# A change to a kernel

A Trainium2 kernel in raw Bass. Each change is traced through the code before it is run; then its result is given, and at the end why.

## The inputs

From the reference program:

~~~python
D_MODEL = 1024
BATCH = 1
SEQ = 512
DEPTH = 1
DEC_BATCH = 1
DEC_SEQ = 512
PAST_LEN = 128
GRID_W = 64
QBLK = 128
D_PLE = 256
EPS = 1e-6
H_A = 4
DH_A = 64
W_A = H_A * 2 * DH_A
H_B = 8
KV_B = 2
REP_B = H_B // KV_B
DH_B = 64
W_B = H_B * DH_B
ROPE_THETA = 10000.0
H_C = 8
DH_C = 64
W_C = H_C * DH_C
NA_ROWS = 8
NA_COLS = 16
T5_BUCKETS = 32
T5_MAX_DIST = 128
IN_SIZES = (
    2 * H_A * DH_A, 2 * H_A * DH_A, W_A, W_A,
    W_B, KV_B * DH_B, KV_B * DH_B, W_B,
    W_C, W_C, W_C, W_C,
    3 * D_MODEL,
)
IN_W = sum(IN_SIZES)
kernel_name = "hybrid_diff_gqa_natten_encoder"
_drawn_inputs = setup_inputs
def setup_inputs(seed: int = 0) -> dict:
    key = jax.random.key(seed)
    ks = jax.random.split(key, 20)
    f32 = jnp.float32
    def nrm(k, shape, scale):
        return jax.random.normal(k, shape, f32) * scale
    return {
        "x_prompt": nrm(ks[0], (BATCH, SEQ, D_MODEL), 1.0),
        "x_sample": nrm(ks[1], (DEC_BATCH, DEC_SEQ, D_MODEL), 1.0),
        "p_prompt": nrm(ks[2], (DEPTH, BATCH, SEQ, D_PLE), 1.0),
        "p_sample": nrm(ks[3], (DEPTH, DEC_BATCH, DEC_SEQ, D_PLE), 1.0),
        "t5_table": nrm(ks[4], (T5_BUCKETS, 2 * H_A), 0.2),
        "pre_norm_g": 1.0 + nrm(ks[5], (DEPTH, D_MODEL), 0.1),
        "w_in": nrm(ks[6], (DEPTH, D_MODEL, IN_W), D_MODEL ** -0.5),
        "lambda_qk": nrm(ks[7], (DEPTH, 4, DH_A), 0.1),
        "subln_g": 1.0 + nrm(ks[8], (DEPTH, 2 * DH_A), 0.1),
        "q_norm_g": 1.0 + nrm(ks[9], (DEPTH, DH_B), 0.1),
        "k_norm_g": 1.0 + nrm(ks[10], (DEPTH, DH_B), 0.1),
        "na_rpb": nrm(ks[11], (DEPTH, H_C, 2 * NA_ROWS - 1, 2 * NA_COLS - 1), 0.2),
        "w_branch_a": nrm(ks[12], (DEPTH, W_A, D_MODEL), W_A ** -0.5),
        "w_branch_b": nrm(ks[13], (DEPTH, W_B, D_MODEL), W_B ** -0.5),
        "w_branch_c": nrm(ks[14], (DEPTH, W_C, D_MODEL), W_C ** -0.5),
        "w_out": nrm(ks[15], (DEPTH, D_MODEL, D_MODEL), D_MODEL ** -0.5),
        "post_norm_g": 1.0 + nrm(ks[16], (DEPTH, D_MODEL), 0.1),
        "w_ple_proj": nrm(ks[17], (DEPTH, D_PLE, D_MODEL), D_PLE ** -0.5),
        "w_ple_gate": nrm(ks[18], (DEPTH, D_MODEL, D_MODEL), D_MODEL ** -0.5),
    }
def setup_inputs(seed=0):
    import zlib
    import numpy as np
    out = dict(_drawn_inputs(seed))
    spreads = {}
    factors = {'q_norm_g': 8.0, 'k_norm_g': 8.0, 'na_rpb': 3.795}
    for name, (base, spread) in spreads.items():
        noise = np.random.default_rng([zlib.crc32(name.encode()), seed]).standard_normal(out[name].shape)
        drawn = base * np.exp(spread * noise) if base else spread * noise
        out[name] = __import__('jax').numpy.asarray(drawn.astype(out[name].dtype))
    for name, factor in factors.items():
        out[name] = (out[name] * factor).astype(out[name].dtype)
    return out
~~~

## The kernel

This version passes the check below. Parts that the changes do not touch are left out, as marked.

~~~python
import concourse.bass as bass
from concourse import mybir
from contextlib import ExitStack
F32 = mybir.dt.float32
F32R = mybir.dt.float32r
ALU = mybir.AluOpType
ACT = mybir.ActivationFunctionType
AX = mybir.AxisListType
P = 128
D = 1024
KC = D // P
TOK = 1024
TILES = TOK // P
GROUPS = 2
SEQ = TOK // GROUPS
# ... lines 16 to 19 left out
HD = 64
UNITS = 4
D_PLE = 256
T5 = 32
REL = 2 * SEQ - 1
ZW = 16 * 6 + 64 * 7 + 16
WIN = (ROWS - 1) * GRID_W + 48
NBIAS = 7 * P
EPS = 1e-6
LAMBDA_INIT = 0.2
SCALE = HD ** -0.5
NEG = -3.0e38
LEAD = 8
# ... lines 33 to 45 left out
N_A = 0
# ... lines 47 to 58 left out
def build_program(nc, w_qkvg_a, w_qg_b, w_qkvg_c, w_gates, w_branch, w_out, w_pg, w_pe,
# ... lines 60 to 62 left out
    with ExitStack() as ctx:
        def sb(name, shape, dt=F32):
            return ctx.enter_context(nc.sbuf_tensor(name, shape, dt))
        def sem(name):
            return ctx.enter_context(nc.semaphore(name))
        h_hi = sb("h_hi", [P, KC, TOK], F32R)
        h_lo = sb("h_lo", [P, KC, TOK], F32R)
# ... lines 70 to 73 left out
        q_hi = sb("q_hi", [P, TOK], F32R)
        q_lo = sb("q_lo", [P, TOK], F32R)
        k_hi = sb("k_hi", [P, TOK], F32R)
        k_lo = sb("k_lo", [P, TOK], F32R)
        v_hi = sb("v_hi", [P, TILES, 3 * HD], F32R)
        v_lo = sb("v_lo", [P, TILES, 3 * HD], F32R)
        vg = sb("vg", [P, TOK])
# ... lines 81 to 83 left out
        tables = sb("tables", [P, 2 * NBIAS + ZW])
        stage = sb("stage", [P, 2, TOK])
        ident = sb("ident", [P, P])
# ... lines 87 to 90 left out
        ps = ctx.enter_context(nc.psum_tensor("ps", [P, 8, 512], F32))
        bias = tables[:, 0:2 * NBIAS].rearrange("p (e n) -> p e n", e=2)
        bias_a = [bias] + [m[:, 2 * i:2 * i + 2, :, :].rearrange("p t k q -> p (t k q)")[:, 0:2 * NBIAS]
                           .rearrange("p (e n) -> p e n", e=2) for i in range(1, UNITS)]
        raw = tables[:, 2 * NBIAS:]
        rope_tab = tables[:, 0:1280]
        rope_buf = tables[:, 1280:1280 + TOK]
        lambda_in = tables[:, 256:256 + 4 * HD]
        neg_half = small[:, 0:1]
        lam = small[:, 1:2]
        subg = small[:, 2:3]
        ones2 = small[:, 4:6]
        lam_sum = small[:, 6:8]
        lam_exp = small[:, 8:10]
        x_ss = small[:, 16:24]
        x_rstd = small[:, 24:32]
        a_ss = small[:, 32:64]
# ... lines 108 to 114 stand in the diff
        f_saved = sem("t5_bias_in_sbuf")
        f_stored = sem("t5_bias_in_dram")
        raw_in = sem("raw_bias_in")
        raw_used = sem("raw_bias_spread")
# ... lines 119 to 121 left out
        w_ready = sem("w_split")
        block_done = sem("block_done")
        half_done = sem("half_block_done")
        qa_hi_done = sem("a_q_hi_done")
        qa_ready = sem("a_q_split")
        ka_hi_done = sem("a_k_hi_done")
        ka_ready = sem("a_k_split")
        va_plain = sem("a_v_plain_saved")
        va_turned = sem("a_v_turned")
        va_hi_done = sem("a_v_hi_done")
        va_ready = sem("a_v_split")
        ga_tanh = sem("a_gate_tanh_done")
        ga_ready = sem("a_gate_ready")
        first_plain = sem("first_b_plain_saved")
# ... lines 136 to 142 stand in the diff
        h_hi_done = sem("h_hi_done")
        h_ready = sem("h_split")
        q_hi_done = sem("q_hi_done")
        q_ready = sem("q_split")
# ... lines 147 to 157 left out
        rope_turned = sem("rope_turned")
        rope_in = sem("rope_tables_in")
        v_zeroed = sem("v_zeroed")
        scores = sem("scores_done")
# ... lines 162 to 166 left out
        p_turned = sem("probs_turned")
        p0_turned = sem("probs_half0_turned")
# ... lines 169 to 172 left out
        mixed = sem("values_mixed")
# ... lines 174 to 198 left out
        out_w_split = sem("w_out_split")
        first_hi_done = sem("first_mt_hi_done")
        first_ready = sem("first_mt_split")
# ... lines 202 to 217 left out
        banks = lambda b: ps[:, b:b + 2, :].rearrange("p b n -> p (b n)")
        flat = lambda t: t[:, :, :].rearrange("p a n -> p (a n)")
        x_row = lambda t: m[:, t, :, :].rearrange("p k q -> p (k q)")
# ... lines 221 to 225 left out
        lhs = [(q_hi, q_lo), (k_hi, k_lo)]
        pg_parts = [(y_hi, y_lo), (h_hi[:, 0:4, :].rearrange("p a n -> p (a n)"),
                                   h_lo[:, 0:4, :].rearrange("p a n -> p (a n)"))]
        p_hi, p_lo = flat(v_hi), flat(v_lo)
        x2t = [(hi[:, :], lo[:, :]) for hi, lo in lhs] + [(h_hi[:, k, :], h_lo[:, k, :]) for k in range(4, KC)]
        p_raw = y[:, 2:4, :].rearrange("p a n -> p (a n)")
        o_tile = lambda c: y[:, c, 0:512]
        e_tile = lambda c: vg[:, c * 512:(c + 1) * 512]
# ... lines 234 to 239 stand in the diff
        ones_sq = x_row(1)[:, SEQ:SEQ + P]
        first_k, first_q, first_v = x_row(2), x_row(3), x_row(4)
        first_side = x_row(6)
        RAW_ROW = [2 * NBIAS + ZW, P]
# ... lines 244 to 292 left out
            def done(self, eng, instruction):
                instruction.then_inc(self.counter, 1)
                self.n += 1
                eng.wait_ge(self.counter, self.base + self.n)
# ... lines 297 to 304 left out
        def _(sp):
            def load_w(n, slot, src):
                sp.wait_ge(w_ready, LEAD + n - 1)
                sp.dma_start(stage[:, slot, 0:src.shape[-1]], src).then_inc(w_in_slot[slot], 16)
            def one(blocks, i):
                return blocks[bass.ds(i, 1)].rearrange("a p n -> (a p) n")
            def load_merge_start(b):
                for f in range(2):
                    load_w(N_MERGE[b] + f, (N_MERGE[b] + f) % 2, w_gates[b * KC + f])
            def load_merge_rest(b):
                n = N_MERGE[b]
                with sp.Fori(0, KC - 2) as f:
                    load_w(n + 2 + 2 * f, n % 2, one(w_branch, b * KC + f))
                    load_w(n + 3 + 2 * f, (n + 1) % 2, one(w_gates, b * KC + 2 + f))
                for f in range(2):
                    load_w(n + 14 + f, (n + f) % 2, w_branch[b * KC + 6 + f])
            def load_rope(gain, swapped):
                sp.dma_start(rope_tab[:, 0:512], rope_cos).then_inc(rope_in, 16)
# ... lines 323 to 341 stand in the diff
            for c in range(2):
                sp.sem_inc(o_stored[c], LEAD)
            def load_raw(i):
                for part in range(2):
# ... lines 346 to 349 left out
            for n in range(2, 4):
                load_w(N_A + n, n % 2, w_qkvg_a[N_A + n])
            for i in range(1, UNITS + 1):
                for k in range(2):
                    load_w(N_A + 4 * i + k, k, w_qkvg_a[4 * i + k])
# ... lines 355 to 372 left out
            def load_raw_c(i):
                sp.wait_ge(rope_turned, LEAD + UNITS + 1)
# ... lines 375 to 399 left out
            sp.wait_ge(out_w_split, LEAD + EARLY)
            sp.dma_start(vg[:, :], post_g.broadcast_to([P, D])).then_inc(g_in, 16)
            for c in range(2):
                sp.dma_start(y[:, c, :], x_tok[c]).then_inc(xr_in[c], 16)
# ... lines 404 to 406 left out
            with sp.Fori(1, TILES // 2) as i:
                for c in range(2):
                    load_w(N_PG[0] + 2 * i + c, c, one(w_pg, 2 * i + c))
                    sp.wait_ge(x2_ready, LEAD + 2 * i + c - 1)
                    sp.dma_start(y[:, c, :], one(x_tok, 2 * i + c)).then_inc(xr_in[c], 16)
# ... lines 412 to 419 left out
            for e in range(len(EMBEDS)):
                if 1 <= e < KC // 2:
                    for c in range(2):
                        load_w(N_PG[1] + 2 * e + c, c, w_pg[KC + 2 * e + c])
# ... lines 424 to 427 left out
        def _(pool):
            steps = Steps(pool_step)
            def inv_sqrt(dst, src, signal):
                n = src.shape[-1]
                nc.gpsimd.tensor_tensor(dst, src, neg_half.broadcast_to([P, n]), ALU.pow).then_inc(signal, 1)
# ... lines 433 to 441 stand in the diff
                hi = w_hi[:, slot, 0:width] if hi is None else hi
                nc.gpsimd.tensor_tensor(dst, stage[:, slot, 0:width], f32(hi), ALU.subtract).then_inc(w_ready, 1)
            def split_merge(b, chunks):
                n, slot = N_MERGE[b], N_MERGE[b] % 2
                with pool.Fori(chunks.start, chunks.stop) as f:
                    split_w(n + 3 + 2 * f, 1 - slot)
                    split_w(n + 4 + 2 * f, slot, width=512)
            def spread_bias(i):
                if i == 1:
                    pool.wait_ge(x_turned, LEAD + TILES)
# ... lines 452 to 458 left out
                    pool.wait_ge(raw_used, LEAD + 2 * i + part + 1)
                pool.sem_inc(bias_ready, 1)
            def y_rstd(c):
# ... lines 462 to 468 stand in the diff
            for i in range(UNITS):
                n = N_A + 4 * i + 4
                split_w(n, 0)
# ... lines 472 to 480 left out
            inv_sqrt(head_rstd, head_ss, head_pow)
            pool.wait_ge(mixed, LEAD + 2 * UNITS)
            nc.gpsimd.memset(f32(v_hi[:, :, HD:2 * HD]), 0.0)
            nc.gpsimd.memset(f32(v_lo[:, :, HD:2 * HD]), 0.0).then_inc(v_zeroed, 1)
            y_rstd(2 * UNITS - 1)
            def finish_rope(n, side):
# ... lines 487 to 493 left out
                nc.gpsimd.tensor_tensor(heads, heads, rstd, ALU.mult).then_inc(roped, 1)
# ... lines 495 to 556 left out
            def out_tile(i, c, last):
                cols = bass.ds((2 * i + c) * 512, 512)
                split_w(N_PG[0] + 2 * i + c, c, dst=y_lo[:, cols], width=512, hi=y_hi[:, cols])
                if last:
                    for k in range(2):
                        split_w(N_PE + k, k, dst=w_lo[:, k, :])
                pool.wait_ge(r_var, LEAD + 2 * i + c + 1)
                inv_sqrt(x_rstd[:, c:c + 1], x_ss[:, c:c + 1], r_pow)
# ... lines 565 to 569 left out
            for k in range(KC):
                cols = slice(k * 512, (k + 1) * 512)
                split_w(N_PG[1] + k, k % 2, dst=pg_parts[1][1][:, cols], width=512, hi=pg_parts[1][0][:, cols])
        @block.tensor
# ... lines 574 to 580 stand in the diff
            pe.sem_inc(block_done, LEAD + N_MERGE[0])
            def project_part(slot, bank, k, first, last):
                for part, (w, h) in enumerate([(w_hi, h_hi), (w_hi, h_lo), (w_lo, h_hi)]):
                    for g in range(GROUPS):
                        done = mm(ps[:, bank + g, :], w[:, slot, k * P:(k + 1) * P],
                                  h[:, k, g * SEQ:(g + 1) * SEQ],
                                  start=first and part == 0, stop=last and part == 2)
                return done
            def project(n, slot, bank, chunks=range(KC)):
                if 0 in chunks:
                    pe.wait_ge(w_ready, LEAD + n + 1)
                for k in chunks:
                    done = project_part(slot, bank, k, k == 0, k == KC - 1)
# ... lines 594 to 603 left out
            def turn(src, bank, signal):
                for t in range(TILES):
                    done = nc.tensor.transpose(banks(bank)[:, t * P:(t + 1) * P], src[:, t * P:(t + 1) * P],
                                               ident[:, :])
                done.then_inc(signal, 1)
            def score(t):
# ... lines 610 to 616 left out
                done.then_inc(scores, 1)
# ... lines 618 to 622 left out
            def mix(g):
# ... lines 624 to 628 left out
                done.then_inc(mixed, 1)
# ... lines 630 to 792 left out
            def start_half_c(T, name, unit, g):
# ... lines 794 to 807 left out
                if g == 0:
                    pe.wait_ge(w_ready, LEAD + n + 1)
            def project_pieces(T, pieces):
                for name, unit, g, bank, k in pieces:
# ... lines 812 to 817 left out
                    if k == KC - 1:
                        done.then_inc(half_done, 1)
# ... lines 820 to 837 left out
            def merge_branch(b, f, n, slot):
# ... lines 839 to 844 left out
                pe.wait_ge(w_ready, LEAD + n + 1)
                for c in range(UNITS):
                    if isinstance(f, int) and f == 0:
                        pe.wait_ge(y_split, LEAD + UNITS * b + c + 1)
                    for part, (w, yy) in enumerate([(w_hi, y_hi), (w_hi, y_lo), (w_lo, y_hi)]):
                        for g in range(GROUPS):
                            done = mm(ps[:, branch_bank(f) + g, :], w[:, slot, c * P:(c + 1) * P],
# ... lines 852 to 854 left out
            def merge_rest(b):
# ... lines 856 to 859 left out
                with pe.Fori(1, KC // 2 - 1) as j:
                    for c in range(2):
                        f = 2 * j + c
                        merge_branch(b, f, n + 2 + 4 * j + 2 * c, slot)
# ... lines 864 to 898 stand in the diff
            for T in range(TILES_A):
                if T % 2 == 0 and T + 2 < TILES_A:
                    score_pair(T + 2)
                half_step(T, between_a)
# ... lines 903 to 905 left out
            turn(first_v, 6, turned)
# ... lines 907 to 909 left out
            turn(rope_buf, 2, rope_turned)
# ... lines 911 to 1054 left out
        def _(act):
# ... lines 1056 to 1064 left out
            def split_w(n, slot, uses, dst=None, width=TOK, free=False):
                act.wait_ge(w_in_slot[slot], 16 * uses)
                if dst is None:
                    if not free:
                        act.wait_ge(block_done, LEAD + n - 1)
                    dst = w_hi[:, slot, 0:width]
                nc.scalar.copy(dst, stage[:, slot, 0:width]).then_inc(w_hi_done, 1)
# ... lines 1072 to 1114 left out
            def exp_a(T):
                act.wait_ge(maxed, LEAD + T + 1)
                for e in range(2):
                    probs = s[:, T % 2, e, :]
                    done = nc.scalar.activation(probs, probs, ACT.Exp, bias=stat[:, T % 2, 2 + e:3 + e],
                                                accum_out=stat[:, T % 2, 4 + e:5 + e])
# ... lines 1121 to 1141 left out
            def half_out(T):
                name, unit, g = half_of(T)
                c = 2 * unit + g
                cols = slice(g * SEQ, (g + 1) * SEQ)
                src = ps[:, half_bank(T), :]
                act.wait_ge(half_done, LEAD + 5 + T)
                if name in ("q", "k"):
                    act.wait_ge(scores, LEAD + QT * (c - 1))
                    dst, scale, signal = (q_hi, SCALE, qa_hi_done) if name == "q" else (k_hi, 1.0, ka_hi_done)
# ... lines 1151 to 1157 left out
                else:
                    dst = {"bk": first_k, "bq": first_q, "bv": first_v}[name]
# ... lines 1160 to 1181 left out
            def exp_c(T):
                lo, hi = C_KEYS[T % QT]
                act.wait_ge(maxed, LEAD + BEFORE_C + T + 1)
                for e in range(2):
                    probs = s[:, T % 2, e, 0:(hi - lo) * P]
                    done = nc.scalar.activation(probs, probs, ACT.Exp, bias=stat[:, T % 2, 2 + e:3 + e],
                                                accum_out=stat[:, T % 2, 4 + e:5 + e])
# ... lines 1189 to 1206 left out
            def half_out_c(T):
                name, unit, g = half_of_c(T)
                a, c = LEAD + 2 * UNITS, 2 * unit + g
                cols = slice(g * SEQ, (g + 1) * SEQ)
                src = ps[:, half_bank(T), :]
# ... lines 1212 to 1214 left out
                if name in ("q", "k"):
                    act.wait_ge(scores, LEAD + BEFORE_C + QT * (c - 1))
                    dst, scale, signal = (q_hi, SCALE, qa_hi_done) if name == "q" else (k_hi, 1.0, ka_hi_done)
# ... lines 1218 to 1221 left out
                else:
                    act.wait_ge(y_ready, LEAD + 4 * UNITS + max(c - 1, 0))
                    nc.scalar.activation(vg[:, cols], src, ACT.Tanh, scale=0.5).then_inc(ga_tanh, 1)
            def m0_out(g):
                act.wait_ge(half_done, LEAD + HALVES_A + 5 + TILES_C - 6 + g)
                act.wait_ge(va_turned, LEAD + 4 * UNITS)
# ... lines 1228 to 1230 left out
            def split_c(n):
                i, k = divmod(n - N_C, 4)
                before = LEAD + HALVES_A
                if n == N_MERGE[2] + 2:
                    act.wait_ge(half_done, before + 5 + TILES_C - 6 + 1)
                else:
                    act.wait_ge(half_done, before + n - N_C - 1 if n < N_C + 4 else before + 5 + 8 * i - [8, 7, 4, 3][k])
# ... lines 1238 to 1255 left out
            def split_y(b, c):
# ... lines 1257 to 1260 left out
                act.wait_ge(mixed, LEAD + 8 * (b + 1))
                nc.scalar.copy(y_hi[:, c * TOK:(c + 1) * TOK], y[:, c, :]).then_inc(y_hi_done, 1)
            def merge_tanh(b, f, n, c):
                act.wait_ge(block_done, LEAD + n + 1)
                act.wait_ge(merged, LEAD + b * KC + f - 1)
                nc.scalar.activation(s_row(c), banks(4 + 2 * c), ACT.Tanh, scale=0.5).then_inc(mg_tanh, 1)
            def merge(b):
# ... lines 1268 to 1274 left out
                for c in range(2):
                    chunk(0, c)
                with act.Fori(1, KC // 2 - 1) as j:
                    for c in range(2):
# ... lines 1279 to 1312 stand in the diff
            values_hi_a(-2)
            scale_a(0)
            exp_a(1)
            scale_a(1)
# ... lines 1317 to 1326 left out
            act.wait_ge(rope_turned, LEAD + 1)
# ... lines 1328 to 1333 left out
            act.wait_ge(rope_turned, LEAD + 2)
            q_to_hi(UNITS, 0)
            def attend_b(i, last):
                u = UNITS + i
                n, uses = N_B + 2 * i, N_B // 2 + 2 + i
                for t in range(8):
# ... lines 1340 to 1343 left out
                    if t == 3 and not last:
                        act.wait_ge(rope_turned, LEAD + 2 + i)
# ... lines 1346 to 1359 left out
                if not last:
                    act.wait_ge(rope_turned, LEAD + 3 + i)
# ... lines 1362 to 1412 left out
            def out_tile(i, c, last):
# ... lines 1414 to 1417 left out
                split_w(N_PG[0] + 2 * i + c, c, N_PG[0] // 2 + i + 1,
                        dst=y_hi[:, bass.ds((2 * i + c) * 512, 512)], width=512)
# ... lines 1420 to 1427 left out
            def turned_hi(t):
# ... lines 1429 to 1431 left out
                if t >= KEPT:
                    act.wait_ge(pe_done, LEAD + EMBEDS.index((slot, 1)) + 1)
# ... lines 1434 to 1437 left out
            def embed(e):
# ... lines 1439 to 1441 left out
                if e < KC // 2:
                    for k in range(2):
                        split_w(N_PG[1] + 2 * e + k, k, N_PG[1] // 2 + e + 1,
                                dst=pg_parts[1][0][:, (2 * e + k) * 512:(2 * e + k + 1) * 512], width=512)
                act.wait_ge(pe_done, LEAD + e + 1)
                act.wait_ge(o_ready, LEAD + max(e - 1, 0))
                nc.scalar.activation(e_tile(c), ps[:, c, :], ACT.Tanh, scale=0.5).then_inc(e_tanh, 1)
# ... lines 1449 to 1455 left out
        @block.vector
        def _(dve):
            steps = Steps(dve_step)
            sub = lambda out, whole, hi: nc.vector.tensor_tensor(out, whole, f32(hi), ALU.subtract)
# ... lines 1460 to 1466 stand in the diff
                           diag_ready, y_normed, y_split, merged, mt_ready, r_var, x2_ready, x2_split,
                           p_split, o_ready, dve_step):
                dve.sem_inc(signal, LEAD)
            def mean_square(ss, n, signal):
                nc.vector.tensor_scalar(ss, ss, 1.0 / n, EPS, ALU.mult, ALU.add).then_inc(signal, 1)
            def find_max(u, t):
                dve.wait_ge(scores, LEAD + 8 * u + t + 1)
# ... lines 1474 to 1479 left out
            def norm_probs(u, t):
                p0 = s[:, t % 2, 0, :]
                dve.wait_ge(scales_ready, LEAD + 8 * u + t + 1)
                nc.vector.tensor_scalar(p0, p0, stat[:, t % 2, 6:7], None, ALU.mult).then_inc(normed, 1)
            def probs_lo(u, j):
                for e in range(2):
                    dve.wait_ge(pt0_hi_done if e == 0 else pt_hi_done, half_count(u, j + 1, e, True))
                    dst, src = turned_probs(pt_lo, j, e)
                    sub(dst, src, turned_probs(pt_hi, j, e)[0]).then_inc(pt0_ready if e == 0 else pt_ready, 1)
# ... lines 1489 to 1492 left out
            def take_y(u, i, g):
                dve.wait_ge(mixed, LEAD + 2 * u + g + 1)
                dve.wait_ge(gate_ready, LEAD + u + 1)
                stt(out=y_row(i)[:, g * SEQ:(g + 1) * SEQ], in0=ps[:, 2 + g, :], scalar=0.5,
                    in1=vg[:, g * SEQ:(g + 1) * SEQ], op0=ALU.mult, op1=ALU.mult).then_inc(y_ready, 1)
# ... lines 1498 to 1504 left out
            def q_to_lo(u, bank):
                dve.wait_ge(q_hi_done, LEAD + u + 1)
                stt(out=q_lo[:, :], in0=banks(bank), scalar=SCALE, in1=f32(q_hi[:, :]), op0=ALU.mult,
                    op1=ALU.subtract).then_inc(q_ready, 1)
            def k_to_lo(k_count, bank):
                dve.wait_ge(k_hi_done, LEAD + k_count + 1)
                sub(k_lo[:, :], banks(bank), k_hi[:, :]).then_inc(k_ready, 1)
            def max_a(T):
# ... lines 1513 to 1515 left out
                dve.wait_ge(scores, LEAD + T + 1)
                dve.wait_ge(p_turned, LEAD + max(T - 1, 0))
# ... lines 1518 to 1520 left out
                for e in range(2):
                    done = nc.vector.tensor_tensor_reduce(
                        out=s[:, T % 2, e, :], in0=ps[:, 2 + 2 * (T % 2) + e, :],
                        in1=bias_a[i][:, e, first:first + SEQ], scale=1.0, scalar=NEG, op0=ALU.add, op1=ALU.max,
                        accum_out=st[:, e:e + 1])
# ... lines 1526 to 1537 left out
            def probs_lo_a(T):
                dve.wait_ge(pt_hi_done, LEAD + T + 1)
                dst, src = turned_a(pt_lo, T)
# ... lines 1541 to 1547 left out
            def half_lo(T):
                name, unit, g = half_of(T)
                c = 2 * unit + g
                cols = slice(g * SEQ, (g + 1) * SEQ)
                src = ps[:, half_bank(T), :]
# ... lines 1553 to 1563 left out
            def take_y_a(c):
                i, g = divmod(c, GROUPS)
                cols = slice(g * SEQ, (g + 1) * SEQ)
# ... lines 1567 to 1609 left out
            def split_y(b, c):
                dve.wait_ge(y_hi_done, LEAD + b * UNITS + c + 1)
                sub(y_lo[:, c * TOK:(c + 1) * TOK], y[:, c, :], y_hi[:, c * TOK:(c + 1) * TOK]).then_inc(y_split, 1)
            def merge_add(b, f, n, c):
                gate_row = s_row(c)
                dve.wait_ge(mg_tanh, LEAD + b * KC + f + 1)
                if b == 2 and isinstance(f, int) and f == 0:
                    dve.wait_ge(m0_tanh, LEAD + GROUPS)
# ... lines 1618 to 1622 left out
                if b == 0:
                    stt(out=m_f, in0=by_tile(gate_row), scalar=1.0, in1=by_tile(product), op0=ALU.add,
                        op1=ALU.mult).then_inc(merged, 1)
                else:
                    steps.done(dve, stt(out=gate_row, in0=gate_row, scalar=1.0, in1=product, op0=ALU.add,
                                        op1=ALU.mult))
                    nc.vector.tensor_tensor(m_f, m_f, by_tile(gate_row), ALU.add).then_inc(merged, 1)
            def merge(b, between=None, before_6=None, before_7=None):
# ... lines 1631 to 1637 left out
                with dve.Fori(1, KC // 2 - 1) as j:
                    steps.loop(j - 1, 0 if b == 0 else 2)
                    for c in range(2):
                        chunk(j, c)
                steps.leave(KC // 2 - 2)
                if before_6:
                    before_6()
                merge_add(b, 6, n + 14, 0)
# ... lines 1646 to 1652 stand in the diff
            steps.done(dve, nc.vector.tensor_tensor(prod, rows[:, :, 0, :], rows[:, :, 1, :], ALU.mult))
            nc.vector.tensor_reduce(lam_sum, prod, AX.X, ALU.add).then_inc(lam_summed, 1)
            steps.done(dve, nc.vector.tensor_scalar(subg, subg, 1.0 - LAMBDA_INIT, None, ALU.mult))
# ... lines 1656 to 1691 stand in the diff
            values_lo_a(-2)
            combine(0)
            scales_a(1)
            combine(1)
            for T in range(TILES_A - 2):
                step_a(T)
            def max_c(T):
# ... lines 1699 to 1701 left out
                if t in (0, 1, 3):
                    dve.wait_ge(bias_ready, LEAD + UNITS + 3 * i + [0, 1, 3].index(t) + 1)
                dve.wait_ge(scores, LEAD + BEFORE_C + T + 1)
                dve.wait_ge(p_turned, LEAD + BEFORE_C + T - 1)
                dve.sem_inc(dve_entered, 1)
                st = stat[:, T % 2, :]
                for e in range(2):
                    done = nc.vector.tensor_tensor_reduce(
                        out=s[:, T % 2, e, 0:width], in0=ps[:, 2 + 2 * (T % 2) + e, 0:width],
                        in1=bias[:, e, first:first + width], scale=1.0, scalar=NEG, op0=ALU.add, op1=ALU.max,
                        accum_out=st[:, e:e + 1])
                steps.done(dve, done)
                nc.vector.tensor_scalar(st[:, 2:4], st[:, 0:2], -1.0, None, ALU.mult).then_inc(maxed, 1)
# ... lines 1715 to 1717 left out
            def norm_c(T):
# ... lines 1719 to 1721 left out
                nc.vector.tensor_scalar(p0, p0, stat[:, T % 2, 6:7], None, ALU.mult).then_inc(normed, 1)
            def probs_lo_c(T, e):
                dve.wait_ge(*[(pt0_hi_done, LEAD + BEFORE_C - TILES_C + T + 1), (pt_hi_done, LEAD + BEFORE_C + T + 1)][e])
                dst, src = turned_c(pt_lo, T, e)
                sub(dst, src, turned_c(pt_hi, T, e)[0]).then_inc(pt0_ready if e == 0 else pt_ready, 1)
# ... lines 1727 to 1732 left out
            def half_lo_c(T):
                name, unit, g = half_of_c(T)
                c = 2 * UNITS + 2 * unit + g
                cols = slice(g * SEQ, (g + 1) * SEQ)
                src = ps[:, half_bank(T), :]
                if name == "q":
                    dve.wait_ge(qa_hi_done, LEAD + c + 1)
                    stt(out=q_lo[:, cols], in0=src, scalar=SCALE, in1=f32(q_hi[:, cols]), op0=ALU.mult,
                        op1=ALU.subtract).then_inc(qa_ready, 1)
                elif name == "k":
                    dve.wait_ge(ka_hi_done, LEAD + c + 1)
                    sub(k_lo[:, cols], src, k_hi[:, cols]).then_inc(ka_ready, 1)
# ... lines 1745 to 1748 left out
            def take_y_c(c):
                i, g = divmod(c, GROUPS)
                cols = slice(g * SEQ, (g + 1) * SEQ)
# ... lines 1752 to 1880 left out
            def first_lo():
                out_w_lo(range(4, EARLY))
                dve.wait_ge(first_hi_done, LEAD + 1)
                stt(out=lhs[0][1][:, 0:FIRST], in0=x_row(0)[:, 0:FIRST], scalar=0.5,
                    in1=f32(lhs[0][0][:, 0:FIRST]), op0=ALU.mult, op1=ALU.subtract).then_inc(first_ready, 1)
# ... lines 1886 to 1908 left out
            def turned_lo(t):
# ... lines 1910 to 1913 left out
                cols = slice(slot * 256, (slot + 1) * 256)
# ... lines 1915 to 1944 left out
def kernel(**inputs):
# ... lines 1946 to 1989 left out
    data = dict(
        w_qkvg_a=np.concatenate([zipped(aq, ak, av, ag), blocks(bk, P), queries_b[0:1], blocks(bv, P)]),
# ... lines 1992 to 2000 left out
        x_tok=tokens(f["x_prompt"], f["x_sample"]),
        p_feat=np.ascontiguousarray(p_tok.reshape(TILES, P, 2, P).transpose(3, 0, 2, 1).reshape(P, -1)),
        t5_table=f["t5_table"], t5_onehot=onehot,
        lambda_rows=f["lambda_qk"].reshape(1, 4 * HD),
        pre_g=f["pre_norm_g"].reshape(1, D), post_g=f["post_norm_g"].reshape(1, D),
# ... lines 2006 to 2021 left out
~~~

## The check

Each version is built for the chip and then run in the instruction-level simulator with its race detector on. The run must end, and the outputs must be finite and agree with the reference within bounds. A version can fail by a data race, a semaphore race, a deadlock, NaN or inf, wrong values, a read of memory that it has not written, or a refusal by the build. The simulator fills memory that was never written with NaN and refuses most reads of bytes that still belong to an earlier tile.

## Change 1, to the kernel above

~~~diff
--- before.py
+++ after.py
@@ -108,7 +108,11 @@
         a_rstd = small[:, 64:96]
         head_ss, head_rstd = small[:, 96:112], small[:, 112:128]
         const_in = sem("const_in")
-        x_in = [sem(f"x_in{i}") for i in range(4)]
+        gain_in = sem("pre_gain_in")
+        ident_loaded = sem("ident_in")
+        t5_in = sem("t5_table_in")
+        first_half = sem("first_halves_done")
+        x_in = [sem(f"x_in{i}") for i in range(TILES)]
         lam_summed = sem("lambda_summed")
         lam_exped = sem("lambda_exp")
         f_turned = sem("t5_bias_in_psum")
@@ -136,7 +140,6 @@
         pt_zeroed = sem("pt_corner_zeroed")
         m0_tanh = sem("first_merge_gate_tanh")
         x_sq = sem("x_squared")
-        x_var = sem("x_variance")
         x_pow = sem("x_rstd_ready")
         x_scaled = sem("x_scaled")
         x_turned = sem("x_turned")
@@ -234,6 +237,7 @@
         out_early = [y[:, k, :] for k in range(UNITS)] + [vg[:, :], rope_buf]
         FIRST = (KC - 1) * P
         X_BANKS = [2, 6, 0]
+        FIRST_BANKS = {("q", 0): 4, ("k", 0): 5, ("q", 1): 0, ("k", 1): 1}
         y_squares = x_row(0)[:, 0:SEQ]
         diagonal = x_row(0)[:, SEQ:2 * SEQ]
         v_plain = x_row(1)[:, 0:SEQ]
@@ -323,19 +327,25 @@
                 sp.dma_start(rope_tab[:, 512:1024], rope_sin).then_inc(rope_in, 16)
                 sp.dma_start(rope_tab[:, 1024:1152], gain.broadcast_to([P, P])).then_inc(rope_in, 16)
                 sp.dma_start(rope_tab[:, 1152:1280], swapped.broadcast_to([P, P])).then_inc(rope_in, 16)
-            sp.dma_start(ident[:, :], ident_in).then_inc(const_in, 16)
-            sp.dma_start(vg[:, :], pre_g.broadcast_to([P, D])).then_inc(const_in, 16)
-            sp.dma_start(tables[0:T5, 0:8], t5_table).then_inc(const_in, 16)
-            sp.dma_start(y[0:T5, 1, :], t5_onehot).then_inc(const_in, 16)
+            def load_x(t):
+                sp.dma_start(x_row(t), x_tok[t]).then_inc(x_in[t], 16)
+            for t in range(2):
+                load_x(t)
+            sp.dma_start(vg[:, :], pre_g.broadcast_to([P, D])).then_inc(gain_in, 16)
+            sp.dma_start(ident[:, :], ident_in).then_inc(ident_loaded, 16)
+            for t in range(2, 4):
+                load_x(t)
+            sp.dma_start(tables[0:T5, 0:8], t5_table).then_inc(t5_in, 16)
+            sp.dma_start(y[0:T5, 1, :], t5_onehot).then_inc(t5_in, 16)
+            load_w(N_A, 0, w_qkvg_a[0])
+            for t in range(4, 6):
+                load_x(t)
+            load_w(N_A + 1, 1, w_qkvg_a[1])
+            for t in range(6, TILES):
+                load_x(t)
             sp.dma_start(subg, subln_g).then_inc(const_in, 16)
             sp.dma_start(lambda_in, lambda_rows.broadcast_to([P, 4 * HD])).then_inc(const_in, 16)
             sp.dma_start(mask[:, :, :], c_mask).then_inc(const_in, 16)
-            for c in range(4):
-                if c == 3:
-                    load_w(N_A, 0, w_qkvg_a[0])
-                sp.dma_start(m[:, 2 * c:2 * c + 2, :, :].rearrange("p t k q -> p t (k q)"),
-                             x_tok[2 * c:2 * c + 2].rearrange("t p d -> p t d")).then_inc(x_in[c], 16)
-            load_w(N_A + 1, 1, w_qkvg_a[1])
             sp.wait_ge(f_saved, LEAD + 1)
             sp.dma_start(f_scratch, y[0:8, 0, :]).then_inc(f_stored, 16)
             sp.wait_ge(f_stored, 16)
@@ -433,9 +443,12 @@
             for signal in (raw_used, bias_ready, x_pow, head_pow, roped, y_pow, r_pow, v_zeroed, w_ready, pool_step):
                 pool.sem_inc(signal, LEAD)
             steps.done(pool, nc.gpsimd.memset(neg_half, -0.5))
-            for c in range(TILES // 2):
-                pool.wait_ge(x_var, LEAD + c + 1)
-                inv_sqrt(x_rstd[:, 2 * c:2 * c + 2], x_ss[:, 2 * c:2 * c + 2], x_pow)
+            def x_inv_sqrt(t):
+                pool.wait_ge(x_sq, LEAD + t + 1)
+                nc.gpsimd.tensor_scalar(x_rstd[:, t:t + 1], x_ss[:, t:t + 1], EPS, -0.5, ALU.add, ALU.pow) \
+                    .then_inc(x_pow, 1)
+            for t in range(4):
+                x_inv_sqrt(t)
             def split_w(n, slot, dst=None, width=TOK, hi=None):
                 pool.wait_ge(w_hi_done, LEAD + n + 1)
                 dst = w_lo[:, slot, 0:width] if dst is None else dst
@@ -462,7 +475,11 @@
                 pool.wait_ge(a_var, LEAD + c + 1)
                 inv_sqrt(a_rstd[:, 4 * c:4 * c + 4], a_ss[:, 4 * c:4 * c + 4], y_pow)
             split_w(N_A, 0)
+            for t in range(4, 6):
+                x_inv_sqrt(t)
             split_w(N_A + 1, 1)
+            for t in range(6, TILES):
+                x_inv_sqrt(t)
             spread_bias(0)
             for k in range(2, 4):
                 split_w(N_A + k, k % 2)
@@ -574,7 +591,7 @@
         def _(pe):
             mm = nc.tensor.matmul
             last = UNITS - 1
-            for signal in (f_turned, x_turned, half_done, va_turned, rope_turned, scores, p_turned, p0_turned, mixed,
+            for signal in (f_turned, x_turned, first_half, half_done, va_turned, rope_turned, scores, p_turned, p0_turned, mixed,
                            ss_done, spread, r_done, x2_turned, pe_done):
                 pe.sem_inc(signal, LEAD)
             pe.sem_inc(turned, LEAD + UNITS)
@@ -864,35 +881,45 @@
                         merge_gate(b, f + 2, n + 3 + 4 * j + 2 * c, 1 - slot, c)
                 merge_branch(b, 6, n + 14, slot)
                 merge_branch(b, 7, n + 15, 1 - slot)
-            def first_product(g, chunks):
+            def first_product(name, g, chunks):
+                slot = "qk".index(name)
+                bank = FIRST_BANKS[name, g]
                 if 0 in chunks:
-                    pe.wait_ge(w_ready, LEAD + N_A + 1)
+                    pe.wait_ge(w_ready, LEAD + N_A + slot + 1)
                     pe.wait_ge(h_ready, LEAD + (g + 1) * QT)
                 for k in chunks:
                     for part, (w, h) in enumerate([(w_hi, h_hi), (w_hi, h_lo), (w_lo, h_hi)]):
-                        done = mm(ps[:, 4 + g, :], w[:, 0, k * P:(k + 1) * P], h[:, k, g * SEQ:(g + 1) * SEQ],
+                        done = mm(ps[:, bank, :], w[:, slot, k * P:(k + 1) * P], h[:, k, g * SEQ:(g + 1) * SEQ],
                                   start=k == 0 and part == 0, stop=k == KC - 1 and part == 2)
-                return done
-            pe.wait_ge(const_in, 16 * 7)
+                if KC - 1 in chunks:
+                    done.then_inc(first_half if g == 0 else half_done, 1)
+            def turn_x(t):
+                pe.wait_ge(x_scaled, LEAD + t + 1)
+                if t >= 3:
+                    pe.wait_ge(h_ready, LEAD + t - 2)
+                if t == 4:
+                    pe.wait_ge(f_saved, LEAD + 1)
+                turn(x_row(t), X_BANKS[t % 3], x_turned)
+            pe.wait_ge(ident_loaded, 16)
+            for t in range(4):
+                turn_x(t)
+            pe.wait_ge(t5_in, 32)
+            pe.wait_ge(h_ready, LEAD + 2)
             for c in range(2):
-                done = mm(ps[0:8, c, :], tables[0:T5, 0:8], y[0:T5, 1, c * 512:(c + 1) * 512],
+                done = mm(ps[0:8, X_BANKS[1] + c, :], tables[0:T5, 0:8], y[0:T5, 1, c * 512:(c + 1) * 512],
                           start=True, stop=True)
             done.then_inc(f_turned, 1)
-            for t in range(TILES):
-                pe.wait_ge(x_scaled, LEAD + t + 1)
-                if t == 2:
-                    pe.wait_ge(f_saved, LEAD + 1)
-                if t >= 3:
-                    pe.wait_ge(h_ready, LEAD + t - 2)
-                turn(x_row(t), X_BANKS[t % 3], x_turned)
-                if t >= 4:
-                    first_product(0, range(2 * t - 8, 2 * t - 6))
-            pe.wait_ge(h_ready, LEAD + TILES)
-            first_product(1, range(KC)).then_inc(half_done, 1)
-            pe.wait_ge(w_ready, LEAD + N_A + 2)
-            for k in range(KC):
-                done = project_part(1, 2, k, k == 0, k == KC - 1)
-            done.then_inc(half_done, 1)
+            first_product("q", 0, range(2))
+            turn_x(4)
+            first_product("q", 0, range(2, 5))
+            turn_x(5)
+            first_product("q", 0, range(5, KC))
+            turn_x(6)
+            first_product("k", 0, range(4))
+            turn_x(7)
+            first_product("k", 0, range(4, KC))
+            first_product("q", 1, range(KC))
+            first_product("k", 1, range(KC))
             half_step(-2, lambda T: None)
             score_pair(0)
             half_step(-1, between_a)
@@ -1279,34 +1306,45 @@
                         chunk(j, c)
                 split_w(n + 15, 1 - slot, uses(15), width=512)
                 merge_tanh(b, 7, n + 13, 1)
-            act.wait_ge(f_turned, LEAD + 1)
-            nc.scalar.copy(y[0:8, 0, :], ps[0:8, 0:2, :].rearrange("p b n -> p (b n)")).then_inc(f_saved, 1)
-            act.wait_ge(lam_summed, LEAD + 1)
-            nc.scalar.activation(lam_exp, lam_sum, ACT.Exp).then_inc(lam_exped, 1)
             def square_x(t):
-                act.wait_ge(x_in[t // 2], 16)
+                act.wait_ge(x_in[t], 16)
                 act.wait_ge(x_sq, LEAD + t - 1)
-                nc.scalar.activation(y[:, 2 + t % 2, :], x_row(t), ACT.Square, accum_out=x_ss[:, t:t + 1]) \
-                    .then_inc(x_sq, 1)
-            for t in range(5):
-                square_x(t)
-            for t in range(TILES):
-                if t + 5 < TILES:
-                    square_x(t + 5)
-                if t == 3:
-                    split_w(0, 0, 1)
+                nc.scalar.activation(y[:, 2 + t % 2, :], x_row(t), ACT.Square, scale=1.0 / math.sqrt(D),
+                                     accum_out=x_ss[:, t:t + 1]).then_inc(x_sq, 1)
+            def h_hi_part(t):
                 act.wait_ge(x_turned, LEAD + t + 1)
                 nc.scalar.copy(h_hi[:, :, t * P:(t + 1) * P],
                                banks(X_BANKS[t % 3]).rearrange("p (k q) -> p k q", k=KC)).then_inc(h_hi_done, 1)
+            def first_hi(name, g):
+                act.wait_ge(first_half if g == 0 else half_done, LEAD + 1 + "qk".index(name))
+                dst, signal = (q_hi, qa_hi_done) if name == "q" else (k_hi, ka_hi_done)
+                nc.scalar.activation(dst[:, g * SEQ:(g + 1) * SEQ], ps[:, FIRST_BANKS[name, g], :], ACT.Copy,
+                                     scale=SCALE if name == "q" else 1.0).then_inc(signal, 1)
+            for t in range(4):
+                square_x(t)
+            h_hi_part(0)
+            h_hi_part(1)
+            split_w(0, 0, 1)
+            h_hi_part(2)
+            square_x(4)
+            h_hi_part(3)
+            square_x(5)
             split_w(N_A + 1, 1, 1)
-            act.wait_ge(half_done, LEAD + 1)
-            for g in range(GROUPS):
-                nc.scalar.activation(q_hi[:, g * SEQ:(g + 1) * SEQ], ps[:, 4 + g, :], ACT.Copy, scale=SCALE) \
-                    .then_inc(qa_hi_done, 1)
+            square_x(6)
+            act.wait_ge(f_turned, LEAD + 1)
+            nc.scalar.copy(y[0:8, 0, :], ps[0:8, X_BANKS[1]:X_BANKS[1] + 2, :].rearrange("p b n -> p (b n)")) \
+                .then_inc(f_saved, 1)
+            square_x(7)
+            for t in range(4, TILES):
+                h_hi_part(t)
+                if t == 6:
+                    first_hi("q", 0)
+            act.wait_ge(lam_summed, LEAD + 1)
+            nc.scalar.activation(lam_exp, lam_sum, ACT.Exp).then_inc(lam_exped, 1)
+            first_hi("k", 0)
+            first_hi("q", 1)
             split_a(N_A + 2)
-            act.wait_ge(half_done, LEAD + 2)
-            for g in range(GROUPS):
-                nc.scalar.copy(k_hi[:, g * SEQ:(g + 1) * SEQ], ps[:, 2 + g, :]).then_inc(ka_hi_done, 1)
+            first_hi("k", 1)
             split_a(N_A + 3)
             half_out(-2)
             exp_a(0)
@@ -1460,7 +1498,7 @@
             stt = nc.vector.scalar_tensor_tensor
             for signal in (q_ready, k_ready, v_ready, gate_ready):
                 dve.sem_inc(signal, LEAD + UNITS)
-            for signal in (lam_summed, x_var, x_scaled, h_ready, out_w_split, first_ready,
+            for signal in (lam_summed, x_scaled, h_ready, out_w_split, first_ready,
                            qa_ready, ka_ready, va_ready, ga_ready,
                            head_var, rotated, maxed, scales_ready, normed, pt_ready, pt0_ready,
                            y_ready, ss_saved, a_var,
@@ -1646,7 +1684,38 @@
                 if before_7:
                     before_7()
                 merge_add(b, 7, n + 15, 1)
-            dve.wait_ge(const_in, 16 * 7)
+            def h_scale(t):
+                dve.wait_ge(x_pow, LEAD + t + 1)
+                stt(out=x_row(t), in0=x_row(t), scalar=x_rstd[:, t:t + 1], in1=vg[:, :], op0=ALU.mult,
+                    op1=ALU.mult).then_inc(x_scaled, 1)
+            def h_lo_part(t):
+                dve.wait_ge(h_hi_done, LEAD + t + 1)
+                sub(h_lo[:, :, t * P:(t + 1) * P], banks(X_BANKS[t % 3]).rearrange("p (k q) -> p k q", k=KC),
+                    h_hi[:, :, t * P:(t + 1) * P]).then_inc(h_ready, 1)
+            def first_lo(name, g):
+                src, cols = ps[:, FIRST_BANKS[name, g], :], slice(g * SEQ, (g + 1) * SEQ)
+                if name == "q":
+                    dve.wait_ge(qa_hi_done, LEAD + g + 1)
+                    stt(out=q_lo[:, cols], in0=src, scalar=SCALE, in1=f32(q_hi[:, cols]), op0=ALU.mult,
+                        op1=ALU.subtract).then_inc(qa_ready, 1)
+                else:
+                    dve.wait_ge(ka_hi_done, LEAD + g + 1)
+                    sub(k_lo[:, cols], src, k_hi[:, cols]).then_inc(ka_ready, 1)
+            dve.wait_ge(gain_in, 16)
+            for t in range(3):
+                h_scale(t)
+            h_lo_part(0)
+            h_scale(3)
+            for t in range(1, 4):
+                h_lo_part(t)
+            for t in range(4, 7):
+                h_scale(t)
+            h_lo_part(4)
+            h_scale(7)
+            for t in range(5, TILES):
+                h_lo_part(t)
+            first_lo("q", 0)
+            dve.wait_ge(const_in, 16 * 3)
             steps.done(dve, nc.vector.memset(ones2, 1.0))
             rows = lambda_in.rearrange("p (a b d) -> p a b d", a=2, b=2)
             prod = s[:, 0, 0, 0:2 * HD].rearrange("p (a d) -> p a d", a=2)
@@ -1656,36 +1725,12 @@
             dve.wait_ge(lam_exped, LEAD + 1)
             steps.done(dve, nc.vector.tensor_tensor(lam, lam_exp[:, 0:1], lam_exp[:, 1:2], ALU.subtract))
             steps.done(dve, nc.vector.tensor_scalar(lam, lam, LAMBDA_INIT, None, ALU.add))
-            def h_lo_part(t):
-                dve.wait_ge(h_hi_done, LEAD + t + 1)
-                sub(h_lo[:, :, t * P:(t + 1) * P], banks(X_BANKS[t % 3]).rearrange("p (k q) -> p k q", k=KC),
-                    h_hi[:, :, t * P:(t + 1) * P]).then_inc(h_ready, 1)
-            def mean_square_x(c):
-                dve.wait_ge(x_sq, LEAD + 2 * c + 2)
-                mean_square(x_ss[:, 2 * c:2 * c + 2], D, x_var)
-            mean_square_x(0)
-            for c in range(TILES // 2):
-                dve.wait_ge(x_pow, LEAD + c + 1)
-                for t in range(2 * c, 2 * c + 2):
-                    stt(out=x_row(t), in0=x_row(t), scalar=x_rstd[:, t:t + 1], in1=vg[:, :], op0=ALU.mult,
-                        op1=ALU.mult).then_inc(x_scaled, 1)
-                if c + 1 < TILES // 2:
-                    mean_square_x(c + 1)
-                if c >= 1:
-                    h_lo_part(2 * c - 2)
-                    h_lo_part(2 * c - 1)
-            h_lo_part(TILES - 2)
-            h_lo_part(TILES - 1)
             dve.wait_ge(f_stored, 16)
             dve.wait_ge(x_turned, LEAD + 2)
             nc.vector.memset(ones_sq, 1.0)
-            for g in range(GROUPS):
-                dve.wait_ge(qa_hi_done, LEAD + g + 1)
-                stt(out=q_lo[:, g * SEQ:(g + 1) * SEQ], in0=ps[:, 4 + g, :], scalar=SCALE,
-                    in1=f32(q_hi[:, g * SEQ:(g + 1) * SEQ]), op0=ALU.mult, op1=ALU.subtract).then_inc(qa_ready, 1)
-            for g in range(GROUPS):
-                dve.wait_ge(ka_hi_done, LEAD + g + 1)
-                sub(k_lo[:, g * SEQ:(g + 1) * SEQ], ps[:, 2 + g, :], k_hi[:, g * SEQ:(g + 1) * SEQ]).then_inc(ka_ready, 1)
+            first_lo("k", 0)
+            first_lo("q", 1)
+            first_lo("k", 1)
             max_a(0)
             max_a(1)
             scales_a(0)
~~~

### Trace

1. Hunks in order.
- Semaphores: adds `gain_in`, `ident_loaded`, `t5_in`, `first_half`; `x_in` becomes eight; `x_var` goes.
- `FIRST_BANKS`: q0 in bank 4, k0 in 5, q1 in 0, k1 in 1.
- SP: one x load per tile, constants split over new semaphores. `const_in` keeps only subg, lambda and mask.
- Pool: `x_inv_sqrt(t)` per tile waits `x_sq` and does add and pow. Tiles 4 to 7 stand between the weight splits, before `spread_bias(0)`.
- PE: seeds `first_half`; new order of turns, T5 product (now banks 6,7) and first products.
- ACT: new order; Square scaled by `1.0 / math.sqrt(D)`; per-half hi copies.
- DVE: `x_var` unseeded; new order of `h_scale`, `h_lo_part`, `first_lo`; the lambda block moves behind `first_lo("q", 0)`.

2. Arithmetic and names. Square with scale 1/32 sums x²/1024 into `x_ss[:, t]`; Pool then computes (mean + EPS)^-0.5, the old value. The operands are SBUF columns with fp32 immediates, which GpSimd may take. `math` is not among the first fifteen lines, which are printed in full; an import could stand in the left-out lines, so the printed lines do not settle it. `first_half` is seeded with LEAD on PE. The other new semaphores start at 0 and are waited at 16 or 32, matching one or two DMAs; `const_in` is now waited at 16·3, matching three. Any further `const_in` wait at 112 would be in left-out lines.

3. PSUM banks during the turns. Do tile buffers collide? `X_BANKS` gives t0 2-3, t1 6-7, t2 0-1, t3 2-3, t4 6-7, t5 0-1, t6 2-3, t7 6-7. Turn 3 waits `h_ready` LEAD+1 (t0 read), turn 4 LEAD+2, turn 5 LEAD+3, turn 6 LEAD+4, turn 7 LEAD+5. The T5 product into 6,7 follows `pe.wait_ge(h_ready, LEAD + 2)`, so tile 1 is consumed; turn 4 into the same banks waits `f_saved`. q1 and k1 in banks 0,1 wait `h_ready` LEAD+8, past tile 5's readers. DVE incs `h_ready` after ACT's `h_hi_done`, so each count covers both readers.

4. Deadlock walk. ACT squares 0-3 and copies h_hi 0 and 1, which need turns 0 and 1, which need `h_scale` 0 and 1, which need Pool's first two roots. PE turn 3 needs `x_scaled` LEAD+4: DVE runs h_lo 0, then h_scale 3. ACT's square 4 follows h_hi 2; Pool's root 4 follows split 0, whose `w_hi_done` comes before h_hi 2. Root 6 follows split 1, which ACT issues after square 5. ACT waits `f_turned` before square 7; PE issues that product after turn 3, needing `t5_in` 32 and h_lo 1. DVE's h_scale 6 needs x_sq LEAD+7, which ACT raises before that wait. Turn 4 needs h_scale 4 and `f_saved`, both reachable; h_lo 4 then h_scale 7 feed turn 7. ACT's `first_hi("q", 0)` after h_hi 6 needs `first_half` LEAD+1, raised before turn 6. ACT's `lam_summed` wait follows h_hi 7; DVE reaches it after h_lo 7 and `first_lo("q", 0)`. There is no cycle in the printed lines.

5. Counts. `half_done` rises once for q1 and once for k1, so `half_out(-2)` still waits LEAD+3 as before. `first_hi` waits LEAD+1 and LEAD+2 on either counter. `qa_hi_done` goes q0, q1 and `ka_hi_done` k0, k1, as `first_lo` expects. `split_a(N_A + 2)` follows the wait on q1, the last reader of slot 0; `split_a(N_A + 3)` follows k1, the last reader of slot 1.

6. Banks 0,1 after the products. Could `half_step(-2)` write a bank that DVE's `first_lo("q", 1)` still reads? `half_bank` and the waits of `half_step` are left out, so this stays undecided.

7. The gain and x rows. `h_scale(t)` waits `gain_in` and `x_pow` LEAD+t+1; the root follows ACT's square of the same row, so overwriting `x_row(t)` is ordered. `y[:, 2 + t % 2, :]` is reused behind `x_sq` LEAD+t-1. The T5 product waits `t5_in` 32, so both its operands have landed.

8. The moved lambda block. Which other accesses touch `lambda_in`? It is `tables[:, 256:256 + 4 * HD]`, columns 256 to 511. `bias = tables[:, 0:2 * NBIAS]` is columns 0 to 1791, with NBIAS = 896, and `bias_a = [bias] + ...` makes it unit 0's table. So filling the unit 0 bias overwrites lambda's columns in the first half (e = 0). The left-out body of `spread_bias` has the write itself, but its role follows from `pool.sem_inc(bias_ready, 1)` and from `max_a` reading `bias_a[i]`.

9. What ordered this before? Pool's old loop waited `x_var`, which DVE raised in `mean_square_x`. On DVE that stood after `steps.done(dve, ... tensor_tensor(prod, rows[:, :, 0, :], rows[:, :, 1, :] ...))`, where DVE waits for that product's completion, itself behind `const_in` 16·7. So Pool's `spread_bias(0)`, after the roots, came after both the lambda DMA and its only read. The removed wait carried this ordering without saying so.

10. What orders it now? Before `spread_bias(0)` Pool waits: `x_sq` LEAD+8 (ACT), and `w_hi_done` LEAD+1 and LEAD+2 (ACT). The raw bias itself comes through `f_saved`, `f_stored` and SP's loads; `f_turned` needs `h_ready` LEAD+2, which is DVE's h_lo 1. Every DVE event on that path is h_lo 1, or an h_scale up to 3, or earlier. DVE's lambda read now follows h_lo 7 and `first_lo("q", 0)`, then `dve.wait_ge(const_in, 16 * 3)`. Nothing printed leads from that read back to Pool's write of the bias.

11. Could another line close it? In `spread_bias`, `if i == 1: pool.wait_ge(x_turned, LEAD + TILES)` does not cover unit 0; even `x_turned` LEAD+8 would not follow the lambda read. `raw_in` comes from SP, which issues the loads after `f_stored` and waits for no DVE lambda signal in print. `lam_summed` is awaited in print only by ACT, after square 7. The lambda DMA itself is also unordered: SP issues it before waiting `f_saved`, but the Trainium skill's DMA page says two DMAs through one engine are not ordered in completion; only the semaphore counts, and Pool does not wait `const_in` in print. Left-out lines of `spread_bias` could hold a wait, yet the earlier version needed none.

12. Timing would favour the fault: Pool can begin the spread while PE is still on turn 4 to 7, whereas DVE reads lambda after the eighth tile. The product could then use bias numbers, giving a wrong lambda too; the race is met first.

13. Weighing. Bank order, counts and wait cycles close in print; `math` and `half_bank` stay open. The moved lambda block leaves Pool's write of `tables` columns 256 to 511 unordered with DVE's read of `lambda_in`. The forecast is a data race in SBUF on those columns, reported ahead of any wrong value.

Verdict before the run: it fails with a data race (chance of passing: 12 in 100).

### Result

The version was refused by the build.

~~~text
AssertionError: tensor_scalar on nc.gpsimd: op0=add and op1=pow must each be one of bypass, add, subtract, mult, max, min, is_equal, is_gt, is_ge, is_le, is_lt, the Pool engine's TENSOR_SCALAR op set (neuron-cc: NCC_IXCG966 "Instruction engine check failed (Pool)"; a bit-vector op pair is a Vector-engine-only form there, NCC_IBIR766). not_equal and the bit-vector ops run on nc.vector.tensor_scalar; divide, pow, mod and abs_max on neither engine's tensor_scalar
  line 2063, in kernel: build_program(nc, **args)
  line 437, in build_program: @block.gpsimd
  line 451, in _: x_inv_sqrt(t)
  line 448, in x_inv_sqrt: nc.gpsimd.tensor_scalar(x_rstd[:, t:t + 1], x_ss[:, t:t + 1], EPS, -0.5, ALU.add, ALU.pow) \
~~~

## Trying a fix

The build refuses `tensor_scalar on nc.gpsimd: op0=add and op1=pow`. `add` is in the listed Pool set and `pow` is not; the message adds that `pow` runs on neither engine's tensor_scalar. The added `x_inv_sqrt(t)` folds the EPS addition and the -0.5 power into that one instruction. The repair needs a legal addition, a completion wait through `steps.done`, then `inv_sqrt`, whose Pool `tensor_tensor` power built before, raising `x_pow` per tile. Two further faults of the change lie behind it. Step 2 left `math` open: no printed line imports it, and `square_x` needs only 1/32, which `D ** -0.5` gives exactly. Steps 8 to 11 hold: with the lambda block moved, the bias write is unordered after DVE's read of `lambda_in`, so the patch makes Pool wait for `lam_summed` before `spread_bias(0)`.

~~~diff
--- before.py
+++ after.py
@@ -446,6 +446,6 @@
             def x_inv_sqrt(t):
                 pool.wait_ge(x_sq, LEAD + t + 1)
-                nc.gpsimd.tensor_scalar(x_rstd[:, t:t + 1], x_ss[:, t:t + 1], EPS, -0.5, ALU.add, ALU.pow) \
-                    .then_inc(x_pow, 1)
+                steps.done(pool, nc.gpsimd.tensor_scalar(x_ss[:, t:t + 1], x_ss[:, t:t + 1], 1.0, EPS, ALU.mult, ALU.add))
+                inv_sqrt(x_rstd[:, t:t + 1], x_ss[:, t:t + 1], x_pow)
             for t in range(4):
                 x_inv_sqrt(t)
@@ -481,4 +481,5 @@
             for t in range(6, TILES):
                 x_inv_sqrt(t)
+            pool.wait_ge(lam_summed, LEAD + 1)
             spread_bias(0)
             for k in range(2, 4):
@@ -1310,5 +1311,5 @@
                 act.wait_ge(x_in[t], 16)
                 act.wait_ge(x_sq, LEAD + t - 1)
-                nc.scalar.activation(y[:, 2 + t % 2, :], x_row(t), ACT.Square, scale=1.0 / math.sqrt(D),
+                nc.scalar.activation(y[:, 2 + t % 2, :], x_row(t), ACT.Square, scale=D ** -0.5,
                                      accum_out=x_ss[:, t:t + 1]).then_inc(x_sq, 1)
             def h_hi_part(t):
~~~

Both `mult` and `add` are in the Pool set, `inv_sqrt` is a form that built before, and the scale no longer needs `math`. Pool's step counter gains eight counted steps. The `lam_summed` wait closes no cycle in print: DVE's lambda block needs only roots, splits 0 and 1 and the first q half, all issued by Pool earlier. Remaining risks are another wait on the old `const_in` total and the unprinted bank waits of `half_step`. Chance of passing: 76 in 100.

The patched version passed the check.

The run confirms that the split addition and power build and that the three hunks pass together; the patched version was not run on a chip. No run shown tested the `math` or `lam_summed` hunk alone, and calling `math` a fault guessed at left-out lines. Calling the lost lambda order a fault also rests on left-out lines, since part of the body of `spread_bias`, with the write itself, is not printed. The split of the addition and the power cures the refusal. The `lam_summed` wait puts the unit 0 spread after the last turn; where SBUF has room, placing `lambda_in` outside `tables` would remove the suspected overlap of bytes instead. "needs only roots, splits 0 and 1 and the first q half, all issued by Pool earlier" is false: the block also needs the turns, `f_saved` and `const_in`, and PE issues the q half.

## Why change 1 failed

The rule that decides the case is the build's own: both ops of a `tensor_scalar` on `nc.gpsimd` must come from the Pool engine's set for that instruction. The traceback leads to the first call, in `for t in range(4)`, so the refusal comes while the Pool program is being written.

Before the change Pool only raised the power here, and DVE's `mean_square` had already added EPS.

On a chip. The build refuses this version, so no program exists and nothing reaches a chip.

The trace in hindsight. Step 2 went wrong. It says of the new instruction's SBUF columns and fp32 immediates that "GpSimd may take" them. It tested where the operands lie and what kind they are, and assumed that the ops were allowed. The unchanged `inv_sqrt` a few lines above reaches pow through `tensor_tensor` and a column filled by `nc.gpsimd.memset(neg_half, -0.5)`. That detour was the printed hint to treat the new form as unproven. Step 2 was right to leave `math` open.

Steps 8 to 12 follow a suspected second fault, never reached because the program was not built: in the printed lines, the lambda read loses its order against the unit 0 bias write. The patched version adds a wait for that order and passes. This fits the suspicion, but no run shows the race in a version without the wait.

Step 12's timing is likewise not run. Step 13 and the verdict name the wrong failure: they forecast a data race, but the build refuses the version before any race can be met.

To carry over. When a change fuses two operations into one engine instruction, check each op against that engine's set for that very instruction, as well as its operands. If the code already reaches the op by a different instruction, ask why before accepting the fused form.
